# A change to a kernel

A Trainium2 kernel in Tile. Each change is traced through the code before it is run; then its result is given, and at the end why.

## The inputs

From the reference program:

~~~python
D_MODEL = 1024
BATCH = 1
SEQ = 512
DEPTH = 2
D_MIX = D_MODEL
N_MIXERS = 4
G_WIDTH = D_MIX // N_MIXERS
HEAD_DIM = 64
N_GROUP_HEADS = G_WIDTH // HEAD_DIM
D_FF = 2816
RMS_EPS = 1e-6
POOL_WINDOWS = (2, 4, 8, 16)
POOL_CH = G_WIDTH // len(POOL_WINDOWS)
RWKV_HEADS = N_GROUP_HEADS
RWKV_N = HEAD_DIM
RWKV_W_RANK = 64
RWKV_A_RANK = 32
RWKV_G_RANK = 64
RWKV_SIZES = (G_WIDTH, G_WIDTH, G_WIDTH, RWKV_W_RANK, RWKV_A_RANK, RWKV_G_RANK)
RWKV_COLS = sum(RWKV_SIZES)
RWKV_LN_EPS = 64e-5
NSA_HEADS = N_GROUP_HEADS
NSA_CMP_LEN = 32
NSA_CMP_STRIDE = 16
NSA_CMP_HIDDEN = 128
NSA_SEL_BLOCK = 64
NSA_TOP_N = 16
NSA_WINDOW = 512
NSA_QBLK = 64
NSA_FORCE_BONUS = 1e4
NSA_NEG = -1e9
NSA_SIZES = (G_WIDTH,) + (HEAD_DIM,) * 6 + (3 * NSA_HEADS,)
NSA_COLS = sum(NSA_SIZES)
CONV_WIDTH = 3
CONV_COLS = 3 * G_WIDTH
P_SIZES = (G_WIDTH, RWKV_COLS, NSA_COLS, CONV_COLS)
P_TOTAL = sum(P_SIZES)
kernel_name = "hybrid_parallel_heads_block"
~~~

The reference program's inputs, by name, type and shape:

~~~text
x: float32 [1, 512, 1024]
ffn1_norm: float32 [2, 1024]
ffn1_w_gate: float32 [2, 1024, 2816]
ffn1_w_up: float32 [2, 1024, 2816]
ffn1_w_down: float32 [2, 2816, 1024]
mix_norm: float32 [2, 1024]
w_in: float32 [2, 1024, 2604]
pool_w: float32 [2, 4, 64, 64]
pool_scale: float32 [2, 256]
rwkv_mu: float32 [2, 928]
rwkv_w0: float32 [2, 256]
rwkv_w_up: float32 [2, 64, 256]
rwkv_a0: float32 [2, 256]
rwkv_a_up: float32 [2, 32, 256]
rwkv_g_up: float32 [2, 64, 256]
rwkv_k_k: float32 [2, 256]
rwkv_k_a: float32 [2, 256]
rwkv_r_k: float32 [2, 4, 64]
rwkv_ln_w: float32 [2, 256]
rwkv_ln_b: float32 [2, 256]
nsa_q_norm: float32 [2, 64]
nsa_k_norm: float32 [2, 3, 64]
nsa_cmp_pos: float32 [2, 32, 64]
nsa_cmp_k_w1: float32 [2, 2048, 128]
nsa_cmp_k_w2: float32 [2, 128, 64]
nsa_cmp_v_w1: float32 [2, 2048, 128]
nsa_cmp_v_w2: float32 [2, 128, 64]
conv_w: float32 [2, 3, 256]
w_out: float32 [2, 1024, 1024]
ffn2_norm: float32 [2, 1024]
ffn2_w_gate: float32 [2, 1024, 2816]
ffn2_w_up: float32 [2, 1024, 2816]
ffn2_w_down: float32 [2, 2816, 1024]
~~~

## The kernel

This version passes the check below. Parts that the changes do not touch are left out, as marked.

~~~python
import math
from contextlib import ExitStack
import numpy as np
import concourse.bass as bass
import concourse.tile as tile
from concourse import mybir
from concourse._compat import with_exitstack
F32 = mybir.dt.float32
F32R = mybir.dt.float32r
I32 = mybir.dt.int32
AF = mybir.ActivationFunctionType
ALU = mybir.AluOpType
AX = mybir.AxisListType
PSUM = bass.MemoryType.PSUM
P = 128
DEPTH = 2
D = 1024
S = 512
FF = 2816
NF = FF // P
NFH = NF // 2
NCH = D // P
HD = 64
C = 64
NC = S // C
NEG = -1e9
RMS_EPS = 1e-6
LN_EPS = 64e-5
DECAY = math.exp(-0.5)
GELU_A = 0.044715
GELU_B = math.sqrt(2.0 / math.pi)
NAMES = ["L0", "L1", "k0", "r0", "v0", "k1", "r1", "v1", "q0", "q1", "KS", "VS", "KV",
         "a0", "a1", "c0", "u0", "b0", "c1", "u1", "b1"]
NT = len(NAMES)
def _layout(entries):
    off, pos = {}, 0
    for name, width in entries:
        off[name] = (pos, width)
        pos += width
    return off, pos
CST, NCST = _layout([
    ("ident", 128), ("bd", 128), ("ind", 6 * 32), ("bias", 512), ("cbias", 512), ("rv", 16),
    ("msk", 128), ("off1", 64), ("rmask", 512), ("pfix", 32), ("pinv", 2), ("sc", 1), ("ones", 1), ("slq", 2), ("sl", 16),
])
VEC, NVEC = _layout([
    ("g1", 8), ("gm", 8), ("g2", 8), ("mu", 8), ("w0", 2), ("a0", 2), ("kk", 2), ("ka", 2), ("rk", 2),
    ("lnw", 2), ("lnb", 2), ("qw", 1), ("kw", 1), ("kc", 1), ("conv", 6), ("ps", 2), ("pos", 16),
])
MAT, NMAT = _layout([("wg", 256), ("aup", 256), ("pw", 256), ("w2k", 128), ("w2v", 64)])
def _constants():
    c = np.zeros((P, NCST), np.float32)
    def put(name, a):
        o, w = CST[name]
        c[:, o:o + w] = np.asarray(a, np.float32).reshape(P, w)
    p = np.arange(P)
    put("ident", np.eye(P))
    put("bd", (p[:, None] // 64) == (p[None] // 64))
    ind = np.zeros((P, 6, 32))
    for i in range(6):
        ind[p, i, 2 * i + p // 64] = 1.0
    put("ind", ind)
    slopes = 2.0 ** (-8.0 * np.arange(1, 5) / 4)
    rel = np.arange(512)[None] - 384 - p[:, None]
    put("bias", np.where(rel <= 0, rel, NEG * 256))
    t = 128 * np.arange(4)[None] + p[:, None]
    n = np.arange(32)
    dist = t[:, :, None, None] - (16 * n + 31)[None, None, None]
    ok = (dist >= 0) & (n < 31)
    put("cbias", np.where(ok, -dist + 0 * slopes[None, None, :, None], NEG * 256))
    rv = np.ones((P, 4, 4))
    rv[:31, 0] = 0.0
    put("rv", rv)
    s = p % 64
    put("msk", np.concatenate([s[:, None] < np.arange(64)[None], s[:, None] <= np.arange(64)[None]], 1))
    tb = np.arange(64) // 16
    sb = s // 16
    put("off1", (sb[:, None] % 2 == 0) & (tb[None] == sb[:, None] + 1))
    put("rmask", np.broadcast_to((np.arange(512) % 64 != 0)[None], (P, 512)))
    win = np.stack([np.where(p < 64, 2, 4), np.where(p < 64, 8, 16)], 1)
    tt = np.arange(16)
    put("pfix", 1.0 / np.minimum(tt[None, None] + 1, win[:, :, None]))
    put("pinv", 1.0 / win)
    put("sc", np.where(p < 64, 1.0, 0.5))
    put("ones", np.ones((P, 1)))
    put("slq", np.stack([np.where(p < 64, 0.125 / slopes[2 * j], 0.125 / slopes[2 * j + 1]) for j in range(2)], 1))
    put("sl", np.broadcast_to(np.tile(slopes, 4)[None], (P, 16)))
    return c
class Net:
    def __init__(self, ctx, tc):
        self.ctx, self.tc, self.nc = ctx, tc, tc.nc
        pool = lambda name, bufs, **kw: ctx.enter_context(tc.tile_pool(name=name, bufs=bufs, **kw))
        self.cst = pool("cst", 1)
        self.vp = pool("vp", 2)
        self.hp = pool("hp", 1)
        self.wst = pool("wst", 2)
        self.wsp = pool("wsp", 2)
        self.sm = pool("sm", 2)
        self.tp = pool("tp", 6)
        self.ps = pool("ps", 1, space=PSUM)
        self.dr = pool("dr", 1, space=bass.MemoryType.DRAM)
        self.n = 0
    def nm(self, s):
        self.n += 1
        return f"{s}_{self.n}"
    def psum(self, tag, bufs):
        return self.ps.tile([P, 512], F32, tag=tag, name=self.nm(tag), bufs=bufs)
    def pd(self):
        return self.psum("d", 2)
    def pr(self):
        return self.psum("r", 2)
    def pn(self):
        return self.psum("n", 2)
    def tmp(self):
        return self.tp.tile([P, 528], F32, tag="t", name=self.nm("t"))
    def small(self, n, tag, dt=F32, bufs=2):
        return self.sm.tile([P, n], dt, tag=tag, name=self.nm(tag), bufs=bufs)
    def constants(self, cst):
        t = self.cst.tile([P, NCST], F32, tag="cst", name="cst")
        self.nc.sync.dma_start(t, cst)
        self.c = {k: t[:, o:o + w] for k, (o, w) in CST.items()}
        self.ident = self.c["ident"]
# ... lines 122 to 124 left out
        for g in range(2):
            self.adram.append(self.dr.tile([64, 1040], F32, tag=f"a{g}", name=f"adram{g}"))
            t = self.dr.tile([2, 64, 1040], F32, tag=f"t{g}", name=f"tdram{g}")
            for k in range(2):
                for q in range(4):
                    self.nc.sync.dma_start(t[k, 16 * q:16 * q + 16].rearrange("b (s w) -> (b s) w", w=130),
                                           zero[:, 0:130])
            self.tdram.append(t)
        self.ind = self.c["ind"].rearrange("p (a b) -> p a b", b=32)
    def vectors(self, vec, mat):
        nc = self.nc
        v = self.vp.tile([P, NVEC], F32, tag="vec", name=self.nm("vec"))
        nc.sync.dma_start(v, vec)
        m = self.vp.tile([P, NMAT], F32, tag="mat", name=self.nm("mat"), bufs=1)
        nc.sync.dma_start(m, mat)
        d = self.vp.tile([P, 24], F32, tag="der", name=self.nm("der"))
        self.v = {k: v[:, o:o + w] for k, (o, w) in VEC.items()}
        self.m = {k: m[:, o:o + w] for k, (o, w) in MAT.items()}
        self.om = d[:, 0:8]
        nc.vector.tensor_scalar(self.om, self.v["mu"], -1.0, 1.0, ALU.mult, ALU.add)
        self.hw0 = d[:, 8:10]
        nc.vector.tensor_scalar(self.hw0, self.v["w0"], 0.5, None, ALU.mult)
        self.ha0 = d[:, 10:12]
        nc.vector.tensor_scalar(self.ha0, self.v["a0"], 0.5, None, ALU.mult)
        self.hka = d[:, 12:14]
        nc.vector.tensor_scalar(self.hka, self.v["ka"], 0.5, None, ALU.mult)
        self.oka = d[:, 14:16]
        nc.vector.tensor_scalar(self.oka, self.v["ka"], -0.5, 1.0, ALU.mult, ALU.add)
        self.q8 = d[:, 16:18]
        nc.vector.tensor_scalar(self.q8, self.c["slq"], self.v["qw"], None, ALU.mult)
    def rsqrt(self, v, y, shape):
        nc = self.nc
        n = int(np.prod(shape[1:]))
        i = self.small(n, f"ri{n}", I32)
        h = self.small(n, f"rh{n}")
        u = self.small(n, f"ru{n}")
        nc.vector.tensor_scalar(i, v.bitcast(I32), 1, None, ALU.logical_shift_right)
        nc.vector.tensor_scalar(y.bitcast(I32), i, -1, 0x5F3759DF, ALU.mult, ALU.add)
        nc.vector.tensor_scalar(h, v, -0.5, None, ALU.mult)
        for _ in range(3):
            nc.vector.tensor_mul(u, y, y)
            nc.vector.tensor_mul(u, u, h)
            nc.vector.scalar_tensor_tensor(y, u, 1.5, y, ALU.add, ALU.mult)
    def wload(self, src, n):
        w = self.wst.tile([P, 2048], F32, tag="w", name=self.nm("w"))
        self.nc.sync.dma_start(w[:, :n], src)
        return w
    def split(self, w, n):
        hi = self.wsp.tile([P, 1024], F32R, tag="wh", name=self.nm("wh"))
        lo = self.wsp.tile([P, 1024], F32R, tag="wl", name=self.nm("wl"))
        self.nc.scalar.copy(hi[:, :n], w)
        self.nc.vector.tensor_sub(lo[:, :n], w, hi[:, :n].bitcast(F32))
        return hi, lo
    def mm3(self, ps, wh, wl, xh, xl, n, first=True, last=True):
        for k in range(n):
            sl = slice(k * P, (k + 1) * P)
            self.nc.tensor.matmul(ps, wh[:, sl], xh[:, k], start=(first and k == 0), stop=False)
            self.nc.tensor.matmul(ps, wh[:, sl], xl[:, k], start=False, stop=False)
            self.nc.tensor.matmul(ps, wl[:, sl], xh[:, k], start=False, stop=(last and k == n - 1))
    def sumsq(self, c):
        nc = self.nc
        if c == 0:
            nc.scalar.activation(self.sq, self.x[:, 0], AF.Square)
            return
        t = self.tmp()[:, :S]
        nc.scalar.activation(t, self.x[:, c], AF.Square)
        nc.vector.tensor_add(self.sq, self.sq, t)
    def norm(self, g):
        nc = self.nc
        st = self.pd()
        for i in range(4):
            nc.tensor.matmul(st[:, i:i + 1], self.sq[:, i * P:(i + 1) * P], self.c["ones"],
                             start=True, stop=True)
        v = self.small(4, "nv")
        nc.vector.tensor_scalar(v, st[:, 0:4], 1.0 / D, RMS_EPS, ALU.mult, ALU.add)
        y = self.small(4, "ny")
        self.rsqrt(v, y, [P, 4])
        bc = self.pd()
        for i in range(4):
            nc.tensor.transpose(bc[:, i * P:(i + 1) * P], y[:, i:i + 1].to_broadcast([P, P]), self.ident)
        hh = self.hp.tile([P, NCH, S], F32R, tag="hh", name=self.nm("hh"))
        hl = self.hp.tile([P, NCH, S], F32R, tag="hl", name=self.nm("hl"))
        for c in range(NCH):
            t = self.tmp()[:, :S]
            nc.vector.scalar_tensor_tensor(t, self.x[:, c], g[:, c:c + 1], bc, ALU.mult, ALU.mult)
            nc.scalar.copy(hh[:, c], t)
            nc.vector.tensor_sub(hl[:, c], t, hh[:, c].bitcast(F32))
        return hh, hl
    def ffn(self, g, wgu, wd, last=False):
        nc = self.nc
        hh, hl = self.norm(g)
        wgu = wgu.rearrange("p f a -> p (f a)")
        with self.tc.tile_pool(name=self.nm("ap"), bufs=1) as ap:
            for half in range(2):
                ah = ap.tile([P, NFH, S], F32R, tag="ah", name=self.nm("ah"))
                al = ap.tile([P, NFH, S], F32R, tag="al", name=self.nm("al"))
                for f in range(NFH):
                    ff = half * NFH + f
                    w = self.wload(wgu[:, ff * 2048:(ff + 1) * 2048], 2048)
                    pg, pu = self.pd(), self.pr()
                    for ps, o in ((pg, 0), (pu, 1024)):
                        wh, wl = self.split(w[:, o:o + 1024], 1024)
                        self.mm3(ps, wh, wl, hh, hl, NCH)
                    th = self.tmp()[:, :S]
                    nc.scalar.activation(th, pg, AF.Tanh, scale=0.5)
                    nc.vector.scalar_tensor_tensor(th, th, 1.0, pg, ALU.add, ALU.mult)
                    a = self.tmp()[:, :S]
                    nc.vector.tensor_mul(a, th, pu)
                    nc.scalar.copy(ah[:, f], a)
                    nc.vector.tensor_sub(al[:, f], a, ah[:, f].bitcast(F32))
                for d in range(NCH):
                    w = self.wload(wd[:, half, d], NFH * P)
                    ps = self.pd() if d % 2 == 0 else self.pn()
                    for a, b in ((0, 6), (6, NFH)):
                        wh, wl = self.split(w[:, a * P:b * P], (b - a) * P)
                        self.mm3(ps, wh, wl, ah[:, a:b], al[:, a:b], b - a, a == 0, b == NFH)
                    nc.vector.scalar_tensor_tensor(self.x[:, d], ps, 0.25, self.x[:, d], ALU.mult, ALU.add)
                    if half == 1:
                        if last:
                            nc.sync.dma_start(self.out[d * P:(d + 1) * P], self.x[:, d])
                        else:
                            self.sumsq(d)
    def mix(self, win, wout, cmpk, cmpv):
        nc = self.nc
        hh, hl = self.norm(self.v["gm"])
        nc.gpsimd.dma_start(self.xd, self.x)
        self.xes.close()
        win = win.rearrange("p t a -> p (t a)")
        state = {"w": None}
        def tilep(i):
            if i % 2 == 0:
                n = min(2, NT - i) * 1024
                state["w"] = self.wload(win[:, i * 1024:i * 1024 + n], n)
            ps = self.pd()
            o = (i % 2) * 1024
            wh, wl = self.split(state["w"][:, o:o + 1024], 1024)
            self.mm3(ps, wh, wl, hh, hl, NCH)
            return ps
        with ExitStack() as es:
            self.mp = es.enter_context(self.tc.tile_pool(name=self.nm("mp"), bufs=1))
            self.mixers(tilep, cmpk, cmpv)
        self.open_x()
        for d in range(NCH):
            nc.gpsimd.dma_start(self.x[:, d], self.xd[:, d])
        for d in range(NCH):
            if d % 2 == 0:
                w = self.wload(wout[:, d:d + 2].rearrange("p d a -> p (d a)"), 2048)
            o = (d % 2) * 1024
            wh, wl = self.split(w[:, o:o + 1024], 1024)
            ps = self.pd() if d % 2 == 0 else self.pn()
            self.mm3(ps, wh, wl, self.yh, self.yl, NCH)
            nc.vector.tensor_add(self.x[:, d], self.x[:, d], ps)
            self.sumsq(d)
    def open_x(self):
        self.xes = ExitStack()
        xp = self.xes.enter_context(self.tc.tile_pool(name=self.nm("xp"), bufs=1))
        self.sq = xp.tile([P, S], F32, tag="sq", name=self.nm("sq"))
        self.x = xp.tile([P, NCH, S], F32, tag="x", name=self.nm("x"))
    def mt(self, name, shape, dt=F32, bufs=None):
        kw = {} if bufs is None else {"bufs": bufs}
        return self.mp.tile(shape, dt, tag=name, name=self.nm(name), **kw)
    def yt(self, c):
        t = self.mt(f"y{c}", [P, S])
        self.y[c] = t
        return t
    def mixers(self, tilep, cmpk, cmpv):
        nc = self.nc
        self.y = {}
        sh = {}
        for i in range(8):
            ps = tilep(i)
            sh[NAMES[i]] = self.shift(ps, i)
        rw = Rwkv(self, sh)
        for j in range(2):
            rw.prep(j)
        rw.half(0)
        raw = {}
        for i in range(8, 13):
            ps = tilep(i)
            t = self.ring() if NAMES[i] in ("VS", "KV") else self.mt(NAMES[i], [P, S])
            nc.scalar.copy(t, ps)
            raw[NAMES[i]] = t
        units = self.nsa(raw, sh["L1"], cmpk, cmpv)
        rw.half(1)
        for j in range(2):
            self.pool(j, tilep(13 + j))
        for j in range(2):
            self.conv(j, tilep, 15 + 3 * j)
        self.yh = self.hp.tile([P, NCH, S], F32R, tag="hh", name=self.nm("yh"))
        self.yl = self.hp.tile([P, NCH, S], F32R, tag="hl", name=self.nm("yl"))
        for c in (0, 1, 6, 7):
            self.put(c, slice(0, S), self.y[c])
        for g in range(2):
            for _ in rw.chain(g):
                for _ in range(3):
                    next(units, None)
            rw.out(g)
        for _ in units:
            pass
    def put(self, c, sl, src):
        self.nc.scalar.copy(self.yh[:, c, sl], src)
        self.nc.vector.tensor_sub(self.yl[:, c, sl], src, self.yh[:, c, sl].bitcast(F32))
    def ring(self):
        return self.mt("s", [P, S], bufs=4)
    def uring(self):
        return self.mt("u", [P, 16 + S], bufs=4)
    def shift(self, ps, i):
        nc = self.nc
        name = NAMES[i]
        m = self.tmp()
        nc.gpsimd.memset(m[:, 0:1], 0.0)
        nc.scalar.activation(m[:, 1:S + 1], ps, AF.Copy, scale=self.v["mu"][:, i:i + 1])
        if name[0] == "L":
            t = self.mt(name, [P, S])
        else:
            self.rkv = self.mt("rkv", [P, C + S], bufs=5)
            t = self.rkv[:, C:]
            if name == "v0":
                self.v0 = self.rkv
                nc.gpsimd.memset(self.v0[:, 0:C], 0.0)
        nc.vector.scalar_tensor_tensor(t, ps, self.om[:, i:i + 1], m[:, 0:S], ALU.mult, ALU.add)
        return t
    def headnorm(self, sqs, rows, eps, psum):
        nc = self.nc
        pst = psum()
        for i, (sq, k) in enumerate(sqs):
            nc.tensor.matmul(pst[0:32], self.ind[:, k], sq, start=(i == 0), stop=(i == len(sqs) - 1))
        st = self.tmp()[0:32, :S]
        nc.scalar.copy(st, pst[0:32])
        pt = psum()
        for i in range(4):
            nc.tensor.transpose(pt[:, i * 32:(i + 1) * 32], st[:, i * P:(i + 1) * P], self.ident[0:32, 0:32])
        v = self.small(4 * rows, f"hv{rows}")
        y = self.small(4 * rows, f"hy{rows}")
        src = pt[:, 0:128].rearrange("p (i r) -> p i r", r=32)[:, :, 0:rows]
        v3 = v.rearrange("p (i r) -> p i r", r=rows)
        if eps is None:
            nc.vector.tensor_scalar(v3, src, 1e-24, None, ALU.max)
        else:
            nc.vector.tensor_scalar(v3, src, 1.0 / HD, eps, ALU.mult, ALU.add)
        self.rsqrt(v, y, [P, 4 * rows])
        out = []
        for _, k in sqs:
            b = psum()
            for i in range(4):
                o = rows * i + 2 * k
                w = self.mt("bc", [P, 2, HD])
                nc.gpsimd.tensor_copy(w, y[:, o:o + 2].unsqueeze(2).to_broadcast([P, 2, HD]))
                nc.tensor.transpose(b[:, i * P:(i + 1) * P], w.rearrange("p a b -> p (a b)"), self.ident)
            out.append(b)
        return out
    def nsa(self, raw, L1, cmpk, cmpv):
        nc = self.nc
        v, c = self.v, self.c
        Q = [raw["q0"], raw["q1"]]
        KS, VS, KV = raw["KS"], raw["VS"], raw["KV"]
        VT = self.mt("VT", [P, 4, P])
        pv = self.pn()
        for i in range(4):
            nc.tensor.transpose(pv[:, i * P:(i + 1) * P], VS[:, i * P:(i + 1) * P], self.ident)
        nc.scalar.copy(VT.rearrange("p a b -> p (a b)"), pv)
        self.blocks = self.cmp_blocks(KV)
        sqs = []
        for k, t in enumerate(Q + [KS]):
            sq = self.ring()
            nc.scalar.activation(sq, t, AF.Square)
            sqs.append((sq, k))
        pst = self.pn()
        for i, (sq, k) in enumerate(sqs):
            nc.tensor.matmul(pst[0:32], self.ind[:, k], sq, start=(i == 0), stop=(i == 2))
        st = self.ring()[0:32, :S]
# ... lines 396 to 413 left out
        KW = self.mt("KW", [P, S])
# ... lines 415 to 417 left out
        pg = self.pn()
# ... lines 419 to 435 left out
            nc.vector.tensor_tensor_reduce(sc[:, :w], pq[:, :w], c["bias"][:, S - w:S],
                                           -(2.0 ** (-2 * (h + 1))), 3.0e38, ALU.add, ALU.min, mx)
# ... lines 438 to 464 left out
        def run():
            prev = None
            for u in units:
                sc = scores(*u)
                if prev is not None:
                    values(*prev)
                prev = (sc, *u)
                yield
            values(*prev)
# ... lines 474 to 494 left out
    def compress(self, Q, cmpk, cmpv, gh):
# ... lines 496 to 498 left out
        for which, src in ((0, cmpk), (1, cmpv)):
# ... lines 500 to 516 left out
            nc.vector.tensor_mul(u, u, x)
            pt = self.pn()
            nc.tensor.transpose(pt[:, 0:32], u, self.ident[0:32, 0:32])
            hT = self.mt(f"hT{which}", [P, 4, 32])
            for r in range(1 if which == 0 else 4):
                nc.scalar.copy(hT[:, r], pt[:, 0:32])
            hid.append(hT)
        pk = self.pn()
        nc.tensor.matmul(pk[0:32, 0:P], hid[0][:, 0], self.m["w2k"], start=True, stop=True)
        kc = self.mt("kc", [32, P])
        nc.scalar.copy(kc, pk[0:32, 0:P])
        kq = self.mt("kq", [32, P])
        ss = self.small(1, "kss")
        nc.gpsimd.memset(ss, 1.0)
        nc.scalar.activation(kq[:, 0:64], kc[:, 0:64], AF.Square, accum_out=ss[0:32])
        nc.vector.tensor_scalar(ss, ss, 1.0 / HD, RMS_EPS, ALU.mult, ALU.add)
        rs = self.small(1, "krs")
        self.rsqrt(ss, rs, [P, 1])
        nc.vector.tensor_scalar(kc, kc, rs[0:32], None, ALU.mult)
        pt = self.pn()
        nc.tensor.transpose(pt[:, 0:32], kc, self.ident[0:32, 0:32])
        kbd = self.mt("kbd", [P, 2, 32])
        nc.gpsimd.memset(kbd, 0.0)
        for hf in range(2):
            hs = slice(64 * hf, 64 * hf + 64)
            nc.vector.tensor_scalar(kbd[hs, hf], pt[hs, 0:32], v["kc"][hs], None, ALU.mult)
        pv = self.pn()
        nc.tensor.matmul(pv[:, 0:64], hid[1].rearrange("p a b -> p (a b)"), self.m["w2v"], start=True, stop=True)
        vc = self.mt("vc", [P, 2, 2, HD])
        nc.gpsimd.memset(vc, 0.0)
        for h in range(4):
            hs = slice(32 * h, 32 * h + 32)
            nc.scalar.copy(vc[hs, h // 2, h % 2], pv[hs, 0:64])
        pq = self.pn()
        for i in range(4):
            for j in range(2):
                o = (2 * i + j) * 64
                nc.tensor.matmul(pq[:, o:o + 64], Q[j][:, i * P:(i + 1) * P], kbd.rearrange("p a b -> p (a b)"),
                                 start=True, stop=True)
        E = self.mt("PC", [P, 4, 4, 32])
        ef = E.rearrange("p i h n -> p (i h n)")
        e3 = E.rearrange("p i h n -> p (i h) n")
        bc = lambda a: a.unsqueeze(2).to_broadcast([P, 16, 32])
        nc.vector.tensor_add(ef, pq, c["cbias"])
        nc.vector.tensor_mul(e3, e3, bc(c["sl"]))
        mx = self.small(16, "cmx")
        nc.vector.tensor_reduce(mx, e3, AX.X, ALU.max)
        nc.vector.tensor_sub(e3, e3, bc(mx))
        nc.scalar.activation(ef, ef, AF.Exp)
        sm = self.small(16, "csm")
        nc.vector.tensor_reduce(sm, e3, AX.X, ALU.add)
        nc.vector.reciprocal(sm, sm)
        nc.vector.tensor_mul(sm, sm, c["rv"])
        nc.vector.tensor_mul(sm.rearrange("p (i h) -> p i h", h=4), sm.rearrange("p (i h) -> p i h", h=4), gh[:, :, :, 0])
        nc.vector.tensor_mul(e3, e3, bc(sm))
        return E, vc
    def conv(self, j, tilep, i):
        nc = self.nc
        cw = self.v["conv"]
        pc = tilep(i)
        ct = self.uring()[:, :S]
        nc.scalar.copy(ct, pc)
        pu = tilep(i + 1)
        z = self.uring()[:, :S + 2]
        nc.gpsimd.memset(z[:, 0:2], 0.0)
        nc.vector.tensor_mul(z[:, 2:], ct, pu)
        t = self.yt(6 + j)
        nc.scalar.activation(t, z[:, 0:S], AF.Copy, scale=cw[:, j:j + 1])
        for w in (1, 2):
            nc.vector.scalar_tensor_tensor(t, z[:, w:w + S], cw[:, 2 * w + j:2 * w + j + 1], t, ALU.mult, ALU.add)
        pb = tilep(i + 2)
        nc.vector.tensor_mul(t, t, pb)
    def pool(self, j, pa):
        nc = self.nc
        u = self.uring()
        nc.gpsimd.memset(u[:, 0:16], 0.0)
        nc.scalar.copy(u[:, 16:], pa)
        a = self.uring()
        b = self.uring()
        add = nc.gpsimd.tensor_add
        add(a[:, 1:], u[:, 1:], u[:, :-1])
        nc.gpsimd.memset(a[:, 0:1], 0.0)
        if j == 1:
            nc.gpsimd.memset(b[:, 0:2], 0.0)
            add(b[:, 2:], a[:, 2:], a[:, :-2])
            nc.gpsimd.memset(a[:, 0:4], 0.0)
            add(a[:, 4:], b[:, 4:], b[:, :-4])
        sh = 2 if j == 0 else 8
# ... lines 605 to 611 left out
        pp = self.pn()
        nc.tensor.matmul(pp, self.m["pw"][:, j * P:(j + 1) * P], tot, start=True, stop=True)
        nc.scalar.activation(self.yt(j), pp, AF.Copy, scale=self.v["ps"][:, j:j + 1])
class Rwkv:
    def __init__(self, net, sh):
        self.net, self.sh = net, sh
        nc = net.nc
        self.T0 = sh["L0"]
        nc.scalar.activation(self.T0, self.T0, AF.Tanh, scale=net.c["sc"])
# ... lines 621 to 629 left out
    def prep(self, j):
        net = self.net
        nc, v, c, sh, sav = net.nc, net.v, net.c, self.sh, self.sav
        js = slice(j * P, (j + 1) * P)
        k, r, vv = sh[f"k{j}"], sh[f"r{j}"], sh[f"v{j}"]
        psw = net.pr()
        nc.tensor.matmul(psw, net.m["wg"][0:64, js], self.T0[0:64], start=True, stop=True)
        lw = net.tmp()[:, :S]
        nc.scalar.activation(lw, psw, AF.Tanh, bias=net.hw0[:, j:j + 1], scale=0.5)
        nc.vector.tensor_scalar(lw, lw, -0.5 * DECAY, -0.5 * DECAY, ALU.mult, ALU.add)
        psa = net.pr()
        nc.tensor.matmul(psa, net.m["aup"][0:32, js], sh["L1"][0:32], start=True, stop=True)
        tha = net.tmp()[:, :S]
        nc.scalar.activation(tha, psa, AF.Tanh, bias=net.ha0[:, j:j + 1], scale=0.5)
        cs = net.tmp()[:, :S]
        nc.vector.tensor_tensor_scan(cs, c["rmask"], lw, 0.0, ALU.mult, ALU.add)
        E = net.tmp()[:, :NC * (C + 1)].rearrange("p (a b) -> p a b", b=C + 1)
        nc.gpsimd.memset(E[:, :, 0:1], 1.0)
        nc.scalar.activation(E[:, :, 1:], cs.rearrange("p (a b) -> p a b", b=C), AF.Exp)
        Em = net.tmp()[:, :S].rearrange("p (a b) -> p a b", b=C)
        nc.scalar.activation(Em, cs.rearrange("p (a b) -> p a b", b=C), AF.Exp, scale=-1.0)
        w = net.mt(f"W{j}", [P, NC])
        nc.gpsimd.tensor_copy(w, E[:, :, C])
        self.W.append(w)
        sq = net.tmp()[:, :S]
        nc.scalar.activation(sq, k, AF.Square, scale=v["kk"][:, j:j + 1])
        rb = net.headnorm([(sq, 0)], 2, None, net.pr)[0]
        kk = net.tmp()[:, :S]
        nc.vector.scalar_tensor_tensor(kk, k, v["kk"][:, j:j + 1], rb, ALU.mult, ALU.mult)
        kr = net.mt(f"KR{j}", [P, NC, 2, C])
        r3 = lambda a: a.rearrange("p (a b) -> p a b", b=C)
        nc.vector.tensor_mul(kr[:, :, 0], r3(kk), E[:, :, 0:C])
        nc.vector.tensor_mul(kr[:, :, 1], r3(r), E[:, :, 1:])
        ak = net.mt(f"AK{j}", [P, NC, 2, C])
        nc.vector.scalar_tensor_tensor(kk, tha, 1.0, kk, ALU.add, ALU.mult)
        nc.vector.scalar_tensor_tensor(ak[:, :, j], r3(kk), -0.5, Em, ALU.mult, ALU.mult)
        nc.vector.tensor_scalar(tha, tha, net.hka[:, j:j + 1], net.oka[:, j:j + 1], ALU.mult, ALU.add)
        nc.vector.tensor_mul(tha, tha, k)
        nc.vector.tensor_mul(ak[:, :, 1 - j], r3(tha), Em)
        nc.vector.scalar_tensor_tensor(tha, tha, v["rk"][:, j:j + 1], r, ALU.mult, ALU.mult)
        for g in range(2):
            pv = net.pr()
            for cc in range(4):
                ch = 4 * g + cc
                if j == 0:
                    nc.tensor.transpose(pv[:, cc * P:(cc + 1) * P], net.v0[:, ch * C:(ch + 2) * C], net.ident)
                else:
                    nc.tensor.transpose(pv[0:64, cc * P:(cc + 1) * P], vv[:, ch * C:(ch + 1) * C], net.ident)
            hs = slice(64 * (1 - j), 64 * (2 - j))
            nc.scalar.copy(sav[hs, 4 * g:4 * g + 4, j].rearrange("p a b d -> p a (b d)"),
                           pv[hs].rearrange("p (a b) -> p a b", b=P))
        pb = net.pr()
        nc.tensor.matmul(pb, c["bd"], tha, start=True, stop=True)
        nc.vector.tensor_mul(vv, vv, pb)
        self.bv.append(vv)
        self.KR.append(kr)
        self.AK.append(ak)
    def chain(self, g):
        net = self.net
        nc, sav, KR, W = net.nc, self.sav, self.KR, self.W
        M, T64 = self.M[g], self.T64[g]
        for cc in range(4):
            ch = 4 * g + cc
            H = self.Hb[ch % 5]
# ... lines 694 to 702 left out
            R = net.mt("R", [P, P], bufs=2)
# ... lines 704 to 733 left out
    def out(self, g):
        net = self.net
        nc, v, sav, KR = net.nc, net.v, self.sav, self.KR
        M = self.M[g]
        py = []
        for j in range(2):
            p = net.pr()[:, 0:256]
            p4 = p.rearrange("p (c h v) -> p c h v", c=2, h=2)
            for cc in range(4):
                ch = 4 * g + cc
                H = self.Hb[ch % 5]
# ... lines 745 to 765 left out
        pg = net.pr()
# ... lines 767 to 773 left out
        net = self.net
        nc = net.nc
        bc = lambda a: a.unsqueeze(2).to_broadcast([P, 4, HD])
        y = net.tmp()[:, :S].rearrange("p (j c h v) -> p j c h v", j=2, c=2, h=2)
        yf = y.rearrange("p j c h v -> p j (c h) v")
        mu = net.small(8, "lmu")
# ... lines 780 to 794 left out
    def half(self, g):
        net = self.net
        nc, c, KR, AK, W = net.nc, net.c, self.KR, self.AK, self.W
        M = net.mt("M", [P, 2, 2, 4, 2, C], bufs=2)
# ... lines 799 to 810 left out
        tmp = net.tmp()[0:64]
# ... lines 812 to 821 left out
        T = Tb[:, 0]
# ... lines 823 to 828 left out
        TP = net.mt("T16", [P, 2, 4, C])
        TT = net.mt("TT", [P, 2, 4, C], bufs=2)
# ... lines 831 to 840 left out
        NO = net.tmp()[:, :S].rearrange("p (h c t) -> p h c t", h=2, c=4)
# ... lines 842 to 848 left out
        pu = net.pr()
        for j, cc, hp in insts:
# ... lines 851 to 853 left out
        U = net.tmp()[:, :S].rearrange("p (h c t) -> p h c t", h=2, c=4)
        nc.scalar.copy(f(U), pu)
        pt = net.pr()
        for j, cc, hp in insts:
# ... lines 858 to 861 left out
        for j, cc, hp in insts:
# ... lines 863 to 866 left out
        for j in range(2):
            a = slice(64 * j, 64 * j + 32)
            nc.vector.tensor_add(T32[a].rearrange("p h c t -> p (h c) t"),
                                 p2[a, 0:256].rearrange("p (i t) -> p i t", t=32),
                                 T16[a, :, :, 0:32].rearrange("p h c t -> p (h c) t"))
        nc.vector.tensor_add(f(TT), f(TT), pt)
        p3 = net.pr()
        for j, cc, hp in insts:
            a, b = slice(64 * j, 64 * j + 32), slice(64 * j + 32, 64 * j + 64)
            o = (hp * 4 + cc) * 32
            nc.tensor.matmul(p3[b, o:o + 32], M[a, j, hp, cc, 0, 32:64], T32[a, hp, cc], start=True, stop=True)
        for j in range(2):
            b = slice(64 * j + 32, 64 * j + 64)
            nc.scalar.copy(T32[b].rearrange("p h c t -> p (h c t)"), p3[b, 0:256])
        p4 = net.pr()
        for j, cc, hp in insts:
            a, b = slice(64 * j, 64 * j + 32), slice(64 * j + 32, 64 * j + 64)
            o = (hp * 4 + cc) * 32
            nc.tensor.matmul(p4[a, o:o + 32], T32[b, hp, cc], TT[b, hp, cc, 32:64], start=True, stop=True)
        for j in range(2):
            a = slice(64 * j, 64 * j + 32)
            nc.vector.tensor_copy(TT[a, :, :, 32:64].rearrange("p h c t -> p (h c) t"),
                                  p4[a, 0:256].rearrange("p (i t) -> p i t", t=32))
        for j in range(2):
            ake = net.tmp()[:, :S].rearrange("p (a b) -> p a b", b=P)
            akv = AK[j][:, 4 * g:4 * g + 4].rearrange("p c a b -> p c (a b)")
            nc.vector.tensor_mul(ake, akv, W[j][:, 4 * g:4 * g + 4].unsqueeze(2).to_broadcast([P, 4, P]))
            pk = net.pr()
            for cc in range(4):
                nc.tensor.transpose(pk[:, cc * P:(cc + 1) * P], ake[:, cc], net.ident)
            nc.scalar.copy(akv, pk.rearrange("p (c a) -> p c a", c=4))
        self.M[g], self.T64[g] = M, TT
@with_exitstack
def tile_hybrid_trunk(ctx, tc, x, cst, vec, mat, win, wout, g1, d1, g2, d2, cmpk, cmpv, out):
    nc = tc.nc
    net = Net(ctx, tc)
    net.constants(cst)
    net.open_x()
    net.xd = net.dr.tile([P, NCH, S], F32, tag="xd", name="xd")
    net.out = out
    for c in range(NCH):
        nc.sync.dma_start(net.x[:, c], x[c * P:(c + 1) * P])
        net.sumsq(c)
    for l in range(DEPTH):
        net.vectors(vec[l], mat[l])
        net.ffn(net.v["g1"], g1[l], d1[l])
        net.mix(win[l], wout[l], cmpk[l], cmpv[l])
        net.ffn(net.v["g2"], g2[l], d2[l], last=(l == DEPTH - 1))
    net.xes.close()
def _arrange(i):
    L = DEPTH
    f = lambda n: np.asarray(i[n])
    def chan(a):
        return a.reshape(L, -1, P).transpose(0, 2, 1)
    W = f("w_in")
    A, B = 0, 256
    N = B + 928
    V = N + 652
    z = np.zeros((L, D, 84), np.float32)
    cols = {
        "L0": [(B + 768, 64), (B + 864, 64)], "L1": [(B + 832, 32), (N + 640, 12), z],
        "r0": [(B, 128)], "r1": [(B + 128, 128)], "k0": [(B + 256, 128)], "k1": [(B + 384, 128)],
        "v0": [(B + 512, 128)], "v1": [(B + 640, 128)],
        "q0": [(N, 128)], "q1": [(N + 128, 128)], "KV": [(N + 256, 128)],
        "KS": [(N + 384, 64), (N + 512, 64)], "VS": [(N + 448, 64), (N + 576, 64)],
        "u0": [(V, 128)], "u1": [(V + 128, 128)], "b0": [(V + 256, 128)], "b1": [(V + 384, 128)],
        "c0": [(V + 512, 128)], "c1": [(V + 640, 128)], "a0": [(A, 128)], "a1": [(A + 128, 128)],
    }
    parts = []
    for n in NAMES:
        for e in cols[n]:
            parts.append(W[:, :, e[0]:e[0] + e[1]] if isinstance(e, tuple) else e)
    win = np.concatenate(parts, 2).reshape(L, NCH, P, NT, P).transpose(0, 2, 3, 1, 4).reshape(L, P, NT, D)
    wout = f("w_out").reshape(L, NCH, P, NCH, P).transpose(0, 2, 3, 1, 4).reshape(L, P, NCH, D)
    def gu(n):
        a = np.stack([f(f"{n}_w_gate"), f(f"{n}_w_up")], 1)
        return a.reshape(L, 2, NCH, P, NF, P).transpose(0, 3, 4, 1, 2, 5).reshape(L, P, NF, 2 * D)
    def dn(n):
        a = f(f"{n}_w_down").reshape(L, 2, NFH, P, NCH, P)
        return a.transpose(0, 3, 1, 4, 2, 5).reshape(L, P, 2, NCH, NFH * P)
    mu = f("rwkv_mu")
    pad = np.zeros((L, 96), np.float32)
    mus = np.concatenate([mu[:, 768:832], mu[:, 864:928], mu[:, 832:864], pad, mu[:, 256:384], mu[:, 0:128],
                          mu[:, 512:640], mu[:, 384:512], mu[:, 128:256], mu[:, 640:768]], 1)
    kn = f("nsa_k_norm")
    vecs = [chan(f("ffn1_norm")), chan(f("mix_norm")), chan(f("ffn2_norm")), chan(mus), chan(f("rwkv_w0")),
            chan(f("rwkv_a0")), chan(f("rwkv_k_k")), chan(f("rwkv_k_a")), chan(f("rwkv_r_k").reshape(L, 256)),
            chan(f("rwkv_ln_w")), chan(f("rwkv_ln_b")), chan(np.tile(f("nsa_q_norm"), (1, 2))),
            chan(np.concatenate([kn[:, 1], kn[:, 2]], 1)), chan(np.tile(kn[:, 0], (1, 2))),
            chan(f("conv_w").reshape(L, 768)), chan(f("pool_scale")), chan(f("nsa_cmp_pos").reshape(L, 2048))]
    vec = np.concatenate(vecs, 2)
    mat = np.zeros((L, P, NMAT), np.float32)
    def put(name, a, r0=0, c0=0):
        o = MAT[name][0] + c0
        mat[:, r0:r0 + a.shape[1], o:o + a.shape[2]] = a
    put("wg", f("rwkv_w_up"))
    put("wg", f("rwkv_g_up"), 64)
    put("aup", f("rwkv_a_up"))
    pw = f("pool_w")
    for gi in range(4):
        put("pw", pw[:, gi], 64 * (gi % 2), 128 * (gi // 2) + 64 * (gi % 2))
    put("w2k", np.tile(f("nsa_cmp_k_w2"), (1, 1, 2)))
    put("w2v", f("nsa_cmp_v_w2"))
    cw1 = lambda n: f(n).reshape(L, 16, P, P).transpose(0, 2, 1, 3)
    return {
        "x": f("x")[0].T, "cst": _constants(), "vec": vec, "mat": mat, "win": win, "wout": wout,
        "g1": gu("ffn1"), "d1": dn("ffn1"), "g2": gu("ffn2"), "d2": dn("ffn2"),
        "cmpk": cw1("nsa_cmp_k_w1"), "cmpv": cw1("nsa_cmp_v_w1"),
    }
def kernel(**inputs):
# ... lines 977 to 980 left out
    for name, a in _arrange(inputs).items():
        a = np.ascontiguousarray(a)
        arrays[f"in_{name}"] = a
        args.append(nc.dram_tensor(f"in_{name}", a.shape, mybir.dt.from_np(a.dtype), kind="ExternalInput").ap())
    out = nc.dram_tensor("out", (D, S), F32, kind="ExternalOutput").ap()
# ... lines 986 to 990 left out
~~~

## The check

Each version is built for the chip and then run in the instruction-level simulator with its race detector on. The run must end, and the outputs must be finite and agree with the reference within bounds. A version can fail by a data race, a semaphore race, a deadlock, NaN or inf, wrong values, a read of memory that it has not written, or a refusal by the build. The simulator fills memory that was never written with NaN and refuses most reads of bytes that still belong to an earlier tile. Tile gives a tile its slot at its first write; tiles of one tag take their slots in the order in which the code first writes them, while other ready work may be reordered; a deadlock over slots is found when the kernel is built.

## Change 1, to the kernel above

~~~diff
--- before.py
+++ after.py
@@ -23,6 +23,8 @@
 HD = 64
 C = 64
 NC = S // C
+ALL = slice(0, S)
+HALVES = (slice(0, S // 2), slice(S // 2, S))
 NEG = -1e9
 RMS_EPS = 1e-6
 LN_EPS = 64e-5
@@ -39,7 +41,7 @@
         pos += width
     return off, pos
 CST, NCST = _layout([
-    ("ident", 128), ("bd", 128), ("ind", 6 * 32), ("bias", 512), ("cbias", 512), ("rv", 16),
+    ("ident", 128), ("bd", 128), ("ind", 6 * 32), ("bias", 512), ("cbias", 128), ("rv", 16),
     ("msk", 128), ("off1", 64), ("rmask", 512), ("pfix", 32), ("pinv", 2), ("sc", 1), ("ones", 1), ("slq", 2), ("sl", 16),
 ])
 VEC, NVEC = _layout([
@@ -64,9 +66,9 @@
     put("bias", np.where(rel <= 0, rel, NEG * 256))
     t = 128 * np.arange(4)[None] + p[:, None]
     n = np.arange(32)
-    dist = t[:, :, None, None] - (16 * n + 31)[None, None, None]
+    dist = t[:, :, None] - (16 * n + 31)[None, None]
     ok = (dist >= 0) & (n < 31)
-    put("cbias", np.where(ok, -dist + 0 * slopes[None, None, :, None], NEG * 256))
+    put("cbias", np.where(ok, -dist, NEG * 256))
     rv = np.ones((P, 4, 4))
     rv[:31, 0] = 0.0
     put("rv", rv)
@@ -172,47 +174,48 @@
     def split(self, w, n):
         hi = self.wsp.tile([P, 1024], F32R, tag="wh", name=self.nm("wh"))
         lo = self.wsp.tile([P, 1024], F32R, tag="wl", name=self.nm("wl"))
-        self.nc.scalar.copy(hi[:, :n], w)
-        self.nc.vector.tensor_sub(lo[:, :n], w, hi[:, :n].bitcast(F32))
+        self.cut(hi[:, :n], lo[:, :n], w)
         return hi, lo
+    def cut(self, hi, lo, w):
+        self.nc.scalar.copy(hi, w)
+        self.nc.vector.tensor_sub(lo, w, hi.bitcast(F32))
     def mm3(self, ps, wh, wl, xh, xl, n, first=True, last=True):
         for k in range(n):
             sl = slice(k * P, (k + 1) * P)
             self.nc.tensor.matmul(ps, wh[:, sl], xh[:, k], start=(first and k == 0), stop=False)
             self.nc.tensor.matmul(ps, wh[:, sl], xl[:, k], start=False, stop=False)
             self.nc.tensor.matmul(ps, wl[:, sl], xh[:, k], start=False, stop=(last and k == n - 1))
-    def sumsq(self, c):
+    def sumsq(self, c, sl=ALL):
         nc = self.nc
         if c == 0:
-            nc.scalar.activation(self.sq, self.x[:, 0], AF.Square)
+            nc.scalar.activation(self.sq[:, sl], self.x[:, 0, sl], AF.Square)
             return
-        t = self.tmp()[:, :S]
-        nc.scalar.activation(t, self.x[:, c], AF.Square)
-        nc.vector.tensor_add(self.sq, self.sq, t)
-    def norm(self, g):
-        nc = self.nc
-        st = self.pd()
-        for i in range(4):
-            nc.tensor.matmul(st[:, i:i + 1], self.sq[:, i * P:(i + 1) * P], self.c["ones"],
-                             start=True, stop=True)
-        v = self.small(4, "nv")
-        nc.vector.tensor_scalar(v, st[:, 0:4], 1.0 / D, RMS_EPS, ALU.mult, ALU.add)
-        y = self.small(4, "ny")
-        self.rsqrt(v, y, [P, 4])
-        bc = self.pd()
-        for i in range(4):
+        t = self.tmp()[:, sl]
+        nc.scalar.activation(t, self.x[:, c, sl], AF.Square)
+        nc.vector.tensor_add(self.sq[:, sl], self.sq[:, sl], t)
+    def htiles(self, pool):
+        return [pool.tile([P, NCH, S], F32R, tag=t, name=self.nm(t)) for t in ("hh", "hl")]
+    def norm(self, g, h, hf):
+        nc = self.nc
+        sl = HALVES[hf]
+        st = self.psum("c", 1)
+        for i in range(2):
+            o = hf * 256 + i * P
+            nc.tensor.matmul(st[:, i:i + 1], self.sq[:, o:o + P], self.c["ones"], start=True, stop=True)
+        v = self.small(2, "nv")
+        nc.vector.tensor_scalar(v, st[:, 0:2], 1.0 / D, RMS_EPS, ALU.mult, ALU.add)
+        y = self.small(2, "ny")
+        self.rsqrt(v, y, [P, 2])
+        bc = self.psum("o", 1)[:, 0:256]
+        for i in range(2):
             nc.tensor.transpose(bc[:, i * P:(i + 1) * P], y[:, i:i + 1].to_broadcast([P, P]), self.ident)
-        hh = self.hp.tile([P, NCH, S], F32R, tag="hh", name=self.nm("hh"))
-        hl = self.hp.tile([P, NCH, S], F32R, tag="hl", name=self.nm("hl"))
         for c in range(NCH):
-            t = self.tmp()[:, :S]
-            nc.vector.scalar_tensor_tensor(t, self.x[:, c], g[:, c:c + 1], bc, ALU.mult, ALU.mult)
-            nc.scalar.copy(hh[:, c], t)
-            nc.vector.tensor_sub(hl[:, c], t, hh[:, c].bitcast(F32))
-        return hh, hl
-    def ffn(self, g, wgu, wd, last=False):
-        nc = self.nc
-        hh, hl = self.norm(g)
+            t = self.tmp()[:, 0:256]
+            nc.vector.scalar_tensor_tensor(t, self.x[:, c, sl], g[:, c:c + 1], bc, ALU.mult, ALU.mult)
+            nc.scalar.copy(h[0][:, c, sl], t)
+            nc.vector.tensor_sub(h[1][:, c, sl], t, h[0][:, c, sl].bitcast(F32))
+    def ffn(self, h, wgu, wd, g, nh, spill):
+        nc = self.nc
         wgu = wgu.rearrange("p f a -> p (f a)")
         with self.tc.tile_pool(name=self.nm("ap"), bufs=1) as ap:
             for half in range(2):
@@ -221,10 +224,12 @@
                 for f in range(NFH):
                     ff = half * NFH + f
                     w = self.wload(wgu[:, ff * 2048:(ff + 1) * 2048], 2048)
-                    pg, pu = self.pd(), self.pr()
-                    for ps, o in ((pg, 0), (pu, 1024)):
-                        wh, wl = self.split(w[:, o:o + 1024], 1024)
-                        self.mm3(ps, wh, wl, hh, hl, NCH)
+                    pp = (self.pd(), self.pr())
+                    ws = [self.split(w[:, o:o + 1024], 1024) for o in (0, 1024)]
+                    for sl in HALVES if ff == 0 else (ALL,):
+                        for ps, (wh, wl) in zip(pp, ws):
+                            self.mm3(ps[:, sl], wh, wl, h[0][:, :, sl], h[1][:, :, sl], NCH)
+                    pg, pu = pp
                     th = self.tmp()[:, :S]
                     nc.scalar.activation(th, pg, AF.Tanh, scale=0.5)
                     nc.vector.scalar_tensor_tensor(th, th, 1.0, pg, ALU.add, ALU.mult)
@@ -232,25 +237,42 @@
                     nc.vector.tensor_mul(a, th, pu)
                     nc.scalar.copy(ah[:, f], a)
                     nc.vector.tensor_sub(al[:, f], a, ah[:, f].bitcast(F32))
+                tail = []
                 for d in range(NCH):
                     w = self.wload(wd[:, half, d], NFH * P)
+                    if half == 1 and d >= NCH - 2:
+                        dh = ap.tile([P, NFH * P], F32R, tag=f"dh{d}", name=self.nm("dh"))
+                        dl = ap.tile([P, NFH * P], F32R, tag=f"dl{d}", name=self.nm("dl"))
+                        self.cut(dh, dl, w[:, :NFH * P])
+                        tail.append((d, dh, dl))
+                        continue
                     ps = self.pd() if d % 2 == 0 else self.pn()
                     for a, b in ((0, 6), (6, NFH)):
                         wh, wl = self.split(w[:, a * P:b * P], (b - a) * P)
                         self.mm3(ps, wh, wl, ah[:, a:b], al[:, a:b], b - a, a == 0, b == NFH)
-                    nc.vector.scalar_tensor_tensor(self.x[:, d], ps, 0.25, self.x[:, d], ALU.mult, ALU.add)
-                    if half == 1:
-                        if last:
-                            nc.sync.dma_start(self.out[d * P:(d + 1) * P], self.x[:, d])
-                        else:
-                            self.sumsq(d)
-    def mix(self, win, wout, cmpk, cmpv):
-        nc = self.nc
-        hh, hl = self.norm(self.v["gm"])
-        nc.gpsimd.dma_start(self.xd, self.x)
+                    self.down(ps, d, ALL, half, g, spill)
+                for hf, sl in enumerate(HALVES):
+                    for d, dh, dl in tail:
+                        ps = (self.pd() if d % 2 == 0 else self.pn())[:, 0:256]
+                        self.mm3(ps, dh, dl, ah[:, :, sl], al[:, :, sl], NFH)
+                        self.down(ps, d, sl, half, g, spill)
+                    if tail and g is not None:
+                        self.norm(g, nh, hf)
+    def down(self, ps, d, sl, half, g, spill):
+        nc = self.nc
+        nc.vector.scalar_tensor_tensor(self.x[:, d, sl], ps, 0.25, self.x[:, d, sl], ALU.mult, ALU.add)
+        if half == 1:
+            if g is None:
+                nc.sync.dma_start(self.out[d * P:(d + 1) * P, sl], self.x[:, d, sl])
+            else:
+                self.sumsq(d, sl)
+            if spill and sl.stop == S:
+                nc.gpsimd.dma_start(self.xd[:, d], self.x[:, d])
+    def mix(self, h, win, wout, cmpk, cmpv, g):
+        nc = self.nc
         self.xes.close()
         win = win.rearrange("p t a -> p (t a)")
-        state = {"w": None}
+        state = {"w": None, "first": []}
         def tilep(i):
             if i % 2 == 0:
                 n = min(2, NT - i) * 1024
@@ -258,23 +280,42 @@
             ps = self.pd()
             o = (i % 2) * 1024
             wh, wl = self.split(state["w"][:, o:o + 1024], 1024)
-            self.mm3(ps, wh, wl, hh, hl, NCH)
+            if i < 2:
+                state["first"].append((ps, wh, wl))
+                if i == 1:
+                    for sl in HALVES:
+                        for ps, wh, wl in state["first"]:
+                            self.mm3(ps[:, sl], wh, wl, h[0][:, :, sl], h[1][:, :, sl], NCH)
+                return ps
+            self.mm3(ps, wh, wl, h[0], h[1], NCH)
             return ps
         with ExitStack() as es:
             self.mp = es.enter_context(self.tc.tile_pool(name=self.nm("mp"), bufs=1))
             self.mixers(tilep, cmpk, cmpv)
         self.open_x()
+        self.hes = ExitStack()
+        hp = self.hes.enter_context(self.tc.tile_pool(name=self.nm("h2"), bufs=1))
+        nh = self.htiles(hp)
         for d in range(NCH):
             nc.gpsimd.dma_start(self.x[:, d], self.xd[:, d])
+        ws = {}
         for d in range(NCH):
             if d % 2 == 0:
                 w = self.wload(wout[:, d:d + 2].rearrange("p d a -> p (d a)"), 2048)
             o = (d % 2) * 1024
-            wh, wl = self.split(w[:, o:o + 1024], 1024)
-            ps = self.pd() if d % 2 == 0 else self.pn()
-            self.mm3(ps, wh, wl, self.yh, self.yl, NCH)
-            nc.vector.tensor_add(self.x[:, d], self.x[:, d], ps)
-            self.sumsq(d)
+            ws[d] = self.split(w[:, o:o + 1024], 1024)
+            if d < NCH - 2:
+                self.wout(d, ws[d], ALL)
+        for hf, sl in enumerate(HALVES):
+            for d in (NCH - 2, NCH - 1):
+                self.wout(d, ws[d], sl)
+            self.norm(g, nh, hf)
+        return nh
+    def wout(self, d, w, sl):
+        ps = (self.pd() if d % 2 == 0 else self.pn())[:, sl]
+        self.mm3(ps, *w, self.yh[:, :, sl], self.yl[:, :, sl], NCH)
+        self.nc.vector.tensor_add(self.x[:, d, sl], self.x[:, d, sl], ps)
+        self.sumsq(d, sl)
     def open_x(self):
         self.xes = ExitStack()
         xp = self.xes.enter_context(self.tc.tile_pool(name=self.nm("xp"), bufs=1))
@@ -557,7 +598,9 @@
         ef = E.rearrange("p i h n -> p (i h n)")
         e3 = E.rearrange("p i h n -> p (i h) n")
         bc = lambda a: a.unsqueeze(2).to_broadcast([P, 16, 32])
-        nc.vector.tensor_add(ef, pq, c["cbias"])
+        for i in range(4):
+            nc.vector.tensor_add(E[:, i], pq[:, P * i:P * i + P].rearrange("p (h n) -> p h n", n=32),
+                                 c["cbias"][:, 32 * i:32 * i + 32].unsqueeze(1).to_broadcast([P, 4, 32]))
         nc.vector.tensor_mul(e3, e3, bc(c["sl"]))
         mx = self.small(16, "cmx")
         nc.vector.tensor_reduce(mx, e3, AX.X, ALU.max)
@@ -907,11 +950,23 @@
     for c in range(NCH):
         nc.sync.dma_start(net.x[:, c], x[c * P:(c + 1) * P])
         net.sumsq(c)
+    net.vectors(vec[0], mat[0])
+    h = net.htiles(net.hp)
+    for hf in range(2):
+        net.norm(net.v["g1"], h, hf)
     for l in range(DEPTH):
-        net.vectors(vec[l], mat[l])
-        net.ffn(net.v["g1"], g1[l], d1[l])
-        net.mix(win[l], wout[l], cmpk[l], cmpv[l])
-        net.ffn(net.v["g2"], g2[l], d2[l], last=(l == DEPTH - 1))
+        nh = net.htiles(net.hp)
+        net.ffn(h, g1[l], d1[l], net.v["gm"], nh, True)
+        h = net.mix(nh, win[l], wout[l], cmpk[l], cmpv[l], net.v["g2"])
+        if l + 1 < DEPTH:
+            net.vectors(vec[l + 1], mat[l + 1])
+            nh = net.htiles(net.hp)
+            net.ffn(h, g2[l], d2[l], net.v["g1"], nh, False)
+            net.hes.close()
+            h = nh
+        else:
+            net.ffn(h, g2[l], d2[l], None, None, False)
+    net.hes.close()
     net.xes.close()
 def _arrange(i):
     L = DEPTH
~~~

### Trace

1. The diff in order.
 - Constants `ALL` and `HALVES` are added. `cbias` goes from 512 to 128 columns, and `_constants` builds it as [128, 4, 32].
 - `split` hands its copy and subtract to `cut`. `sumsq` takes a token slice.
 - `htiles` allocates tags `hh`/`hl`. `norm` handles one 256-token half, with PSUM tags `c` and `o` at bufs=1 and smalls of width 2.
 - `ffn` takes ready `h`. Its first gate/up pair runs by halves, and down tiles 6 and 7 of half 1 are held in `dh6/dl6/dh7/dl7`. `down` adds, squares, spills to `xd`, or stores to `out`.
 - `mix` takes `h`; `tilep` defers tiles 0 and 1; pool `h2` opens after the mixers; `wout` runs tiles 6 and 7 by halves.
 - `compress` adds `cbias` in four pieces.
 - The top level moves `vectors` and allocates `h`/`nh`.

2. `cbias`. The old array was -dist broadcast over four heads, and its slope term was multiplied by 0. The new one has shape (128, 4, 32), reshaped to (128, 128). `c["cbias"][:, 32*i:32*i+32].unsqueeze(1).to_broadcast([P, 4, 32])` restores the head axis. For i=3 it reads columns 96 to 127 and `pq` columns 384 to 511, which are the (h, n) pairs of token block 3. Each add has one PSUM input and one SBUF input, which VectorE may take. Values are unchanged.

3. `norm`. For hf=1, `o` is 256 then 384, so `st[:, 0:2]` holds the sums of tokens 256 to 511. The broadcast transposes fill `bc` columns 0 to 255, and x is read at `HALVES[1]`. The two `start=True` matmuls share a bank but are complete one-instruction groups. The Trainium skill's PSUM page says a `first_mm` clears bits over the bank and not data, so column 0 survives. Six visible banks (`d`, `r`, `n` at 2 each) plus `c` and `o` make 8. Other tags in omitted code are not visible.

4. The half-width groups in `ffn`. For ff=0 the order is gate[0:256], up[0:256], gate[256:512], up[256:512]. Does the second `start=True` in the gate bank harm the first half? The first group has run its 24 matmuls by then and gets no further addition, so the cleared bits are never consulted. Two split pairs are live and `wsp` has two slots per tag, so both fit.

5. The tail of `ffn`. In half 0 `tail` is empty, so neither loop body nor `norm` runs. In half 1, d=0..5 go through `down(..., ALL, ...)`, with d=0 overwriting `sq` and the others adding. Tiles 6 and 7 then do tokens 0 to 255 followed by `norm(g, nh, 0)`, and then tokens 256 to 511 followed by `norm(g, nh, 1)`. Each half of `sq` has all eight contributions before its norm. The spill for d=6 fires only when `sl.stop == S`, after both halves of x[:, 6] are final. These places hold.

6. `hh`/`hl` slots in `hp`, bufs=1. In layer 0, `nh` is first written in the tail norm, after the last gate/up matmul has read `h`. `yh` is first written after the last `tilep`. In ffn2 the input lives in `h2`, and the new `hp` pair follows the readers of `yh` in `wout`. Closing order is `hes` before `xes`, last opened first. No slot cycle appears.

7. Space, at ffn2: `hp` 32768, `h2` 32768, `xp` 18432, `ah`/`al` 45056, `dh`/`dl` 4 × 5632 = 22528, `wst` 16384, `wsp` 16384, `tp` 12672, constants 7456, `vec` 640, `mat` 3840, `der` 192. The sum is 209120 bytes of about 208 KiB (the SBUF page's usable figure). That leaves about 3,700 for `sm`; its visible tags take about 2240 with two buffers. The rest of `sm` is in omitted lines, as is the origin of `zero`, so the total cannot be completed. The visible part fits.

8. `tilep` and its caller. For i=0 the code does `ps = self.pd()`, splits the weights, then `state["first"].append((ps, wh, wl))`; `i == 1` is false, so `return ps` comes with no matmul issued. Does anything fill this tile before it is read? The caller in `mixers`, which the diff does not alter, is:
 `ps = tilep(i)` then `sh[NAMES[i]] = self.shift(ps, i)`.
 So at i=0 `self.shift(ps, 0)` is traced at once. It contains `nc.scalar.activation(m[:, 1:S + 1], ps, AF.Copy, ...)` and `nc.vector.scalar_tensor_tensor(t, ps, ...)`. Both read all 512 columns of a `d` tile that has had no write.

9. Could dependency tracking put the matmuls ahead of those reads? The matmuls into this tile are traced only at i=1, inside `for sl in HALVES: for ps, wh, wl in state["first"]`. A read traced before a write of the same tile is ordered as write-after-read, so the writer follows the reader. Tile 1 is fine: its matmuls come before `return ps`, and after the inner loops `ps` is tile 1 again. For i=2 the ordinary path resumes.

10. What does the early read meet? The tile gets its slot by a first write that has not occurred. The `d` slots were last used by ffn down tiles, so the bytes are either an earlier tile's or not owned by any live tile. The check refuses such a read. Had it been let through, L0, the low-rank input of Rwkv, would come from a stale ffn result, giving wrong values. A build-time complaint about a tile read before it is written is the near alternative.

11. Remaining places. `wout` uses `[:, sl]` of one bank per call, and tiles 6 and 7 keep their two split pairs to the end. `vectors(vec[1], ...)` comes after layer 0's mixers have used `mat`. Both close.

12. Weighing. The sums, slots, halves and PSUM groups hold as far as printed. The one certain fault, on every schedule, is the first `shift` of `mix` in layer 0 reading a PSUM tile whose matmuls are issued one call later. The forecast is a refused read of a tile not yet written. A refusal by the build is second, and wrong values are third.

Verdict before the run: it reads memory that it has not written, or goes out of bounds (chance of passing: 4 in 100).

### Result

The version read memory that it had not written, or went out of bounds.

~~~text
RuntimeError: Attempt to read data for psum tensor d_387_2734 (id: 71) accessed memory that's potentially conflicting with
  - d_328_2353 (line 108, id: 61)
  - d_366_2593 (line 108, id: 67)
~~~

## Why change 1 failed

Another version passed the same check. Against the failing version (the hunks that bear on the fault; 4 others are left out):

~~~diff
--- before.py
+++ after.py
@@ -277,16 +284,20 @@
             if i % 2 == 0:
                 n = min(2, NT - i) * 1024
                 state["w"] = self.wload(win[:, i * 1024:i * 1024 + n], n)
-            ps = self.pd()
             o = (i % 2) * 1024
             wh, wl = self.split(state["w"][:, o:o + 1024], 1024)
             if i < 2:
-                state["first"].append((ps, wh, wl))
-                if i == 1:
-                    for sl in HALVES:
-                        for ps, wh, wl in state["first"]:
-                            self.mm3(ps[:, sl], wh, wl, h[0][:, :, sl], h[1][:, :, sl], NCH)
-                return ps
+                state["first"].append((wh, wl))
+                if i == 0:
+                    return None
+                out = [[], []]
+                for hf, sl in enumerate(HALVES):
+                    for q, (wh, wl) in enumerate(state["first"]):
+                        ps = (self.pd() if hf == 0 else self.pn())[:, 0:256]
+                        self.mm3(ps, wh, wl, h[0][:, :, sl], h[1][:, :, sl], NCH)
+                        out[q].append((sl, ps))
+                return out
+            ps = self.pd()
             self.mm3(ps, wh, wl, h[0], h[1], NCH)
             return ps
         with ExitStack() as es:
@@ -332,9 +343,11 @@
         nc = self.nc
         self.y = {}
         sh = {}
-        for i in range(8):
-            ps = tilep(i)
+        tilep(0)
+        for i, ps in enumerate(tilep(1)):
             sh[NAMES[i]] = self.shift(ps, i)
+        for i in range(2, 8):
+            sh[NAMES[i]] = self.shift([(ALL, tilep(i))], i)
         rw = Rwkv(self, sh)
         for j in range(2):
             rw.prep(j)
@@ -369,12 +382,13 @@
         return self.mt("s", [P, S], bufs=4)
     def uring(self):
         return self.mt("u", [P, 16 + S], bufs=4)
-    def shift(self, ps, i):
+    def shift(self, parts, i):
         nc = self.nc
         name = NAMES[i]
         m = self.tmp()
         nc.gpsimd.memset(m[:, 0:1], 0.0)
-        nc.scalar.activation(m[:, 1:S + 1], ps, AF.Copy, scale=self.v["mu"][:, i:i + 1])
+        for sl, ps in parts:
+            nc.scalar.activation(m[:, sl.start + 1:sl.stop + 1], ps, AF.Copy, scale=self.v["mu"][:, i:i + 1])
         if name[0] == "L":
             t = self.mt(name, [P, S])
         else:
@@ -383,7 +397,8 @@
             if name == "v0":
                 self.v0 = self.rkv
                 nc.gpsimd.memset(self.v0[:, 0:C], 0.0)
-        nc.vector.scalar_tensor_tensor(t, ps, self.om[:, i:i + 1], m[:, 0:S], ALU.mult, ALU.add)
+        for sl, ps in parts:
+            nc.vector.scalar_tensor_tensor(t[:, sl], ps, self.om[:, i:i + 1], m[:, sl], ALU.mult, ALU.add)
         return t
     def headnorm(self, sqs, rows, eps, psum):
         nc = self.nc
~~~

The fault is a PSUM tile handed out unwritten. In `mix`, `tilep(0)` takes `ps = self.pd()`, splits its weights, appends `(ps, wh, wl)` to `state["first"]` and returns `ps`. The three-term matmuls for it are issued only inside `if i == 1`.

`mixers` calls `self.shift(ps, 0)` at once, and both its activation and its `scalar_tensor_tensor` read that tile. Counting `nm` calls from the printed code puts this `pd()` at 386 and the down tiles d=4 and second-half d=6 at 327 and 365. One further call in unseen lines gives exactly `d_387`, `d_328` and `d_366`. The message thus names the first tile of `mix` and two earlier `ffn` down tiles.

The deciding rule is the check's: most reads of bytes still belonging to an earlier tile are refused, those in `shift` among them. In the starting kernel the same `shift` lines were safe because `tilep` ran `mm3` before `return ps`.

The repair cures it. `tilep(0)` returns None, `tilep(1)` runs all four half-width groups and returns their tiles, and `mixers` calls `shift` only afterwards, over those parts.

A chip would be harmed too: no matmul precedes the read, and the PSUM page says nothing resets data, so `L0` would be built from stale values (not run).

The trace in hindsight. The forecast was right. Step 8 decided it, by following `return ps` into the unaltered caller; steps 9 and 10 gave the ordering and the earlier owners, and the message's two `d` tiles agree with "last used by ffn down tiles".

Step 7 has one false number: "its visible tags take about 2240 with two buffers". The printed `small` calls give sixteen 32-byte tags plus `cmx` and `csm` at 64 bytes, 640 bytes, or 1280 with two buffers. Its 209120 sum recounts correctly. That step and the bank count in step 3 also depend on left-out lines. The result settles the space doubt: the kernel built and reached the simulator.

To carry over. When a helper that returned a finished PSUM tile is changed to defer its matmuls to a later call, check every caller for reads between the two calls.
